# A change to a kernel

A Trainium2 kernel in raw Bass. Each change is traced through the code before it is run; then its result is given, and at the end why.

## The inputs

From the reference program:

~~~python
D_MODEL = 1024
BATCH = 1
SEQ = 1024
DEPTH = 1
D_MIX = D_MODEL
ATTN_HEADS = 8
ATTN_KV_HEADS = 2
ATTN_HEAD_DIM = 64
ATTN_GROUP = ATTN_HEADS // ATTN_KV_HEADS
WINDOW = 128
BLOCK = 128
N_BUCKETS = 32
MAX_DISTANCE = 128
GDN_HEADS = 4
GDN_HEAD_DIM = 128
CONV_K = 5
CHUNK = 64
N_DIR = 2
D_FF = 4 * D_MODEL
EPS = 1e-6
ATTN_Q = ATTN_HEADS * ATTN_HEAD_DIM
ATTN_KV = ATTN_KV_HEADS * ATTN_HEAD_DIM
GDN_W = GDN_HEADS * GDN_HEAD_DIM
D_IN = ATTN_Q + 2 * ATTN_KV + 4 * GDN_W + 2 * N_DIR * GDN_HEADS
SPLIT_POINTS = (ATTN_Q,
                ATTN_Q + ATTN_KV,
                ATTN_Q + 2 * ATTN_KV,
                ATTN_Q + 2 * ATTN_KV + 3 * GDN_W,
                ATTN_Q + 2 * ATTN_KV + 4 * GDN_W,
                ATTN_Q + 2 * ATTN_KV + 4 * GDN_W + N_DIR * GDN_HEADS)
FOX_HEADS = 8
FOX_HEAD_DIM = 64
FOX_WIDTH = FOX_HEADS * FOX_HEAD_DIM
DIFF_HEADS = 4
DIFF_QK_DIM = 64
DIFF_V_DIM = 2 * DIFF_QK_DIM
DIFF_WIDTH = DIFF_HEADS * DIFF_V_DIM
N_BRANCHES = 2
def setup_inputs(seed=0):
    out = dict(first_inputs(seed))
    for name, value in second_inputs(seed + 1).items():
        if name != "x":
            out[name + "_2"] = value
    return out
def setup_inputs(seed=0):
    import zlib
    import numpy as np
    out = dict(_drawn_inputs(seed))
    spreads = {}
    factors = {'norm_mix_w': 3.206,
     'attn_sink': 64.0,
     'gdn_norm_w': 5.08,
     'norm_ffn_w': 7.595,
     'lambda_q1_2': 64.0,
     'lambda_k1_2': 5.27,
     'lambda_q2_2': 36.08,
     'lambda_k2_2': 27.096}
    for name, (base, spread) in spreads.items():
        noise = np.random.default_rng([zlib.crc32(name.encode()), seed]).standard_normal(out[name].shape)
        drawn = base * np.exp(spread * noise) if base else spread * noise
        out[name] = __import__('jax').numpy.asarray(drawn.astype(out[name].dtype))
    for name, factor in factors.items():
        out[name] = (out[name] * factor).astype(out[name].dtype)
    return out
~~~

## The kernel

This version passes the check below. Parts that the changes do not touch are left out, as marked.

~~~python
import math
from contextlib import ExitStack
import numpy as np
import concourse.bass as bass
from concourse import mybir
ACT = mybir.ActivationFunctionType
ALU = mybir.AluOpType
F32 = mybir.dt.float32
F32R = mybir.dt.float32r
BF16 = mybir.dt.bfloat16
AX_X = mybir.AxisListType.X
P = 128
S, D = 1024, 1024
NT = S // P
KT = D // P
H8, HD = 8, 64
GH, GD = 4, 128
CONV = 5
# ... lines 19 to 25 left out
(N_ATT, N_CONV, N_Z, N_AB, N_OUT1, N_FFN, N_FOX, N_FGT, N_ZA, N_GA, N_QB, N_VB, N_ZB, N_GB, N_BR, N_OUT2, N_END) = (
    0, 6, 18, 22, 23, 31, 95, 107, 108, 112, 122, 130, 134, 138, 144, 152, 160)
# ... lines 28 to 32 left out
C_SEL = C_SIN + S
C_OH = C_SEL + H8 * P
C_ALL = C_OH + 512
V_MIX, V_FFN, V_FIN, V_PRE, V_POST, V_GDN, V_SUB, V_CONV = 0, 8, 16, 24, 32, 40, 41, 42
V_ROWS = V_CONV + 12 * CONV
# ... lines 38 to 73 left out
def build(nc, a, out):
    ctx = ExitStack()
    with ctx:
        used = []
        def sb(name, shape, dt, at):
            size = int(np.prod(shape[1:])) * (2 if dt == BF16 else 4)
            assert at * 1024 + size <= 212832, name
            used.append(name)
            return nc.alloc_sbuf_tensor_at(name, list(shape), dt, offset=16512 + int(at * 1024))
        spent = []
        def sem(name):
            return ctx.enter_context(nc.semaphore(name))
        def mixer_sem(name):
            spent.append(sem(name))
            return spent[-1]
# ... lines 89 to 91 left out
        def dram(name, shape):
            return nc.dram_tensor(name, list(shape), F32, kind="Internal").ap()
        hT = sb("hT", [P, KT, S], F32, 0)
        XAh, XAl = sb("XAh", [P, 4, S], F32R, 32), sb("XAl", [P, 4, S], F32R, 48)
        XBh, XBl = sb("XBh", [P, 4, S], F32R, 64), sb("XBl", [P, 4, S], F32R, 80)
        def xh(k):
            return (XAh if k < 4 else XBh)[:, k % 4]
        def xl(k):
            return (XAl if k < 4 else XBl)[:, k % 4]
        Wraw = sb("Wraw", [P, 2, KT, P], F32, 96)
        Wh, Wl = sb("Wh", [P, 2, KT, P], F32R, 104), sb("Wl", [P, 2, KT, P], F32R, 112)
        K0 = 120
        ident = sb("ident", [P, P], F32, K0)
        ones = sb("ones", [P, P], F32, K0 + 0.5)
        tri = sb("tri", [P, 4, P], F32, K0 + 1)
        pv = sb("pv", [P, V_ROWS], F32, K0 + 3)
        eps = sb("eps", [P, 2], F32, K0 + 3.5)
        negm = sb("negm", [P, 64], F32, K0 + 3.75)
        sums = sb("sums", [P, 64], F32, K0 + 4)
        rden = sb("rden", [P, 64], F32, K0 + 4.25)
        diagb = sb("diagb", [P, P], BF16, K0 + 4.5)
        identb = sb("identb", [P, P], BF16, K0 + 4.75)
        rows = sb("rows", [P, 32], F32, K0 + 5)
        lam = sb("lam", [P, 8], F32, K0 + 5.25)
        abT = sb("abT", [P, NT, 16], F32, K0 + 5.5)
# ... lines 117 to 120 left out
        small = sb("small", [P, 2, 64], F32, K0 + 7)
        R = 128
# ... lines 123 to 128 left out
        PS = ctx.enter_context(nc.psum_tensor("PS", [P, 8, 512], F32))
        def pair(s):
            return PS[:, 2 * s:2 * s + 2, :].rearrange("p b n -> p (b n)")
        w_in = [sem("w_in0"), sem("w_in1")]
        slot_open = sem("slot_open")
        w_ready = sem("w_ready")
        mm_done = sem("mm_done")
        ps_free = sem("ps_free")
# ... lines 137 to 141 left out
        def pairs(eng, n0, count, body):
            with eng.Fori(0, count // 2) as i:
                for s in range(2):
                    body(i * 2 + (n0 + s), i * 2 + s, (n0 + s) % 2)
        def each(n0, count, body):
            for j in range(count):
                body(n0 + j, j, (n0 + j) % 2)
# ... lines 149 to 153 left out
        def cols(w, c0, width=P):
            return w.rearrange("(k p) f -> p k f", p=P)[:, :, c0:c0 + width]
        def load_group(sp, n0, count, w, c0, loop=True):
# ... lines 157 to 200 left out
        def product(pe, n, slot, xs, x_ready=None):
# ... lines 202 to 212 left out
        model = [(k, xh(k), xl(k)) for k in range(KT)]
        half_done, half_free = sem("half_done"), sem("half_free")
# ... lines 215 to 230 left out
        def fill_quota(step, part, steps, tiles):
            at = [(2 * step + part + i) * 48 * tiles // (2 * steps) for i in range(2)]
            return at[1] - at[0]
        def fill_halves(step, steps, tiles):
            lo, hi = step * 48 * tiles // steps, (step + 1) * 48 * tiles // steps
            return range(lo // 24, hi // 24)
# ... lines 237 to 250 left out
        sq_done, sq_used, acc_done, ms_done, root_done, xn_done, xh_done, x_ready = [
            sem(x) for x in ("sq_done", "sq_used", "acc_done", "ms_done", "root_done", "xn_done", "xh_done", "x_ready")]
        def norm_act(act, r, split_out):
            for k in range(KT):
                if 8 * r + k >= 2:
                    act.wait_ge(sq_used, 8 * r + k - 1)
                act.activation(sq[:, k % 2], hT[:, k], ACT.Square).then_inc(sq_done, 1)
            act.wait_ge(ms_done, r + 1)
            act.activation(rstd[:], pair(3), ACT.Sqrt, scale=1.0 / D, bias=eps[:, 0:1]).then_inc(root_done, 1)
            if split_out is not None:
                for k in range(KT):
                    act.wait_ge(xn_done, 8 * split_out + k + 1)
                    act.activation(xh(k), xn[:, k % 2], ACT.Copy).then_inc(xh_done, 1)
        def norm_pe(pe, r):
            pe.wait_ge(acc_done, r + 1)
            for b in range(2):
                mm = pe.matmul(PS[:, 6 + b, :], ones[:], acc[:, b * 512:(b + 1) * 512], start=True, stop=True)
            mm.then_inc(ms_done, 1)
# ... lines 269 to 299 left out
        spill, x_back, store_in = sem("spill"), sem("x_back"), sem("store_in")
        x_scr = dram("x_scr", [P, KT, S])
        z_scr = dram("z_scr", [4, P, S])
        gate_scr = dram("gate_scr", [16, P, S])
        line_scr = dram("line_scr", [P, H8, 512])
# ... lines 305 to 322 left out
        def pe_phase0(pe):
# ... lines 324 to 326 left out
            for g in range(2 * KT):
                k, half, bank = g // 2, g % 2, g % 4
# ... lines 329 to 336 left out
        def act_phase0(act):
            for g in range(0, 2 * KT, 2):
                act.wait_ge(xT_done, g + 1)
                act.activation(hT[:, g // 2, 0:512], PS[:, g % 4], ACT.Copy).then_inc(xT_act, 1)
        def dve_phase0(dve):
# ... lines 342 to 345 left out
            dve.tensor_copy(pv[:], PS[:, 7, 0:V_ROWS])
            for g in range(1, 2 * KT, 2):
                dve.wait_ge(xT_done, g + 1)
                dve.tensor_copy(hT[:, g // 2, 512:1024], PS[:, g % 4]).then_inc(xT_dve, 1)
# ... lines 350 to 372 stand in the diff
                    pool.wait_ge(mm_done, j - 1)
                pool.tensor_copy(Wh[:, j % 2], Wraw[:, j % 2])
# ... lines 375 to 380 stand in the diff
            pool.wait_ge(mm_done, N_AB - 1)
            pool.tensor_copy(Wh[:, s, :, 0:16], Wraw[:, s, :, 0:16])
            pool.drain()
# ... lines 384 to 486 stand in the diff
                pe.wait_ge(w_exp, u + 1)
# ... lines 488 to 608 stand in the diff
        eg = sb("eg", [P, 5, 64], F32, 27)
        gate = sb("gate", [P, NT, 8], F32, 28.25)
        beta = sb("beta", [P, NT, 8], F32, 28.5)
# ... lines 612 to 618 stand in the diff
            "turned", "squared", "summed", "root", "khat", "v_copied", "khat_turned", "kT_copied")]
        def sp_phase3(sp):
            load_group(sp, N_OUT1, 2, a["w_out"], 0, loop=False)
# ... lines 622 to 627 stand in the diff
            return x.unsqueeze(2).to_broadcast([P, x.shape[-1], n])
        def heads(x):
            return x.rearrange("p (h c) -> p h c", c=GD)
        def pe_phase3(pe):
# ... lines 632 to 656 left out
        def act_phase3(act):
# ... lines 658 to 870 left out
        def dve_phase4(dve):
            for p in range(NP2):
# ... lines 873 to 902 left out
                for e in range(2):
# ... lines 904 to 907 left out
                    for d in range(2):
                        dve.wait_ge(d_s[d], s + 1)
                        dve.wait_ge(d_sd[d], s + 1)
                        dve.tensor_tensor(St[d][:], St[d][:], heads(bank(d, 2)), ALU.add).then_inc(d_st[d], 1)
                    dve.drain()
                    for d in range(2):
                        dve.wait_ge(d_o2[d], s + 1)
                        dve.tensor_tensor(t1[e][d][:], t1[e][d][:], heads(bank(d, 3)), ALU.add).then_inc(d_t1[d], 1)
        zT = sb("zT", [P, 4, S], F32, R)
        on = sb("on", [P, 2, 512], F32, 23)
        yg = sb("yg", [P, 2, 512], F32, R + 64)
        msq = sb("msq", [P, 2, 512], F32, R + 68)
        p_on, p_sq, p_ss, p_root, p_n, p_t, p_y, p_hi, p_lo = [mixer_sem("post_" + x) for x in (
            "scaled", "squared", "summed", "root", "normed", "turned", "gated", "hi", "lo")]
        def sp_phase5(sp):
# ... lines 923 to 928 stand in the diff
                act.activation(msq[:, t % 2], on[:, t % 2], ACT.Square).then_inc(p_sq, 1)
                act.wait_ge(p_ss, t + 1)
                act.activation(ss[:, 4 * t:4 * t + 4], ss[:, 4 * t:4 * t + 4], ACT.Sqrt, scale=1.0 / GD, bias=eps[:, 0:1]
                               ).then_inc(p_root, 1)
                act.wait_ge(p_y, t + 1)
                act.activation(XBh[:, :, t * P:(t + 1) * P], heads(yg[:, t % 2]), ACT.Copy).then_inc(p_hi, 1)
        def pe_phase5(pe):
# ... lines 936 to 940 left out
        def dve_phase5(dve):
            dve.wait_ge(z_back, 16)
            def scale(t):
# ... lines 944 to 964 left out
        def sp_phase6(sp):
# ... lines 966 to 1093 left out
        def dve_phase10(dve):
# ... lines 1095 to 1101 left out
            dve.drain()
            dve.tensor_tensor(lf[:, 1], lf[:, 0], lf[:, 1], ALU.subtract)
            dve.drain()
            dve.tensor_tensor_scan(cum[:], lf[:, 2], lf[:, 1], 0.0, ALU.mult, ALU.add)
        aS = sb("aS", [P, 2, S], F32, R + 56)
        gbuf = sb("gbuf", [P, 2, S], F32, R + 64)
# ... lines 1108 to 1112 left out
        gate_out = [late_sem("gate_out0"), late_sem("gate_out1")]
# ... lines 1114 to 1116 left out
        first_piece = [0]
        for u in range(UF):
# ... lines 1119 to 1130 stand in the diff
            def spread(h, half, p):
                if p:
                    pe.wait_ge(f_pt, p)
                if half or h:
                    pe.wait_ge(f_cbc, 2 * h + half)
                pe.matmul(PS[:, 6], sel[:, h * P:(h + 1) * P], cum[:, half * 512:(half + 1) * 512],
                          start=True, stop=True).then_inc(f_cb, 1)
            def scores(u):
# ... lines 1139 to 1148 left out
            def turn(u, c, w, spreads):
# ... lines 1150 to 1159 left out
            def values(u, c, w):
# ... lines 1161 to 1190 left out
        def act_phase11(act):
            def spread_copy(h, half):
# ... lines 1193 to 1195 left out
                act.activation(cB[:, h % 2, half * 512:(half + 1) * 512], PS[:, 6], ACT.Copy).then_inc(f_cbc, 1)
            def exps(u):
                w = (u % NT + 1) * P
                act.wait_ge(f_red, u + 1)
                act.activation(aS[:, u % 2, 0:w], aS[:, u % 2, 0:w], ACT.Exp, bias=negm[:, u:u + 1], scale=-1.0,
                               accum_out=sums[:, u:u + 1]).then_inc(f_exp, 1)
# ... lines 1202 to 1204 left out
            for u in range(UF):
                h, i = divmod(u, NT)
                for c, w in pieces(i):
                    p = first_piece[u] + c
                    if c == 0 and i in (5, 6) and h < H8 - 1:
                        spread_copy(h + 1, i - 5)
# ... lines 1211 to 1217 stand in the diff
            def maxes(u):
                h, i = divmod(u, NT)
                w = (i + 1) * P
                dve.wait_ge(f_s, u + 1)
                if i == 0:
                    dve.wait_ge(f_cbc, 2 * h + 2)
                if u >= 2:
                    dve.wait_ge(f_t, first_piece[u - 1])
                dve.tensor_tensor_reduce(aS[:, u % 2, 0:w], pair(1 + u % 2)[:, 0:w], cB[:, h % 2, 0:w], 1.0, BIG,
                                         ALU.add, ALU.min, negm[:, u:u + 1]).then_inc(f_red, 1)
            def copies(u, c, w):
                p = first_piece[u] + c
                dve.wait_ge(f_t, p + 1)
                if p >= 2:
                    dve.wait_ge(f_pv, p - 1)
                dve.tensor_copy(aPT[:, p % 2, 0:w * P], PS[:, 6, 0:w * P]).then_inc(f_pt, 1)
            def norm(h):
                us = slice(h * NT, h * NT + NT)
                dve.wait_ge(f_exp, h * NT + NT)
                dve.reciprocal(rden[:, us], sums[:, us])
                dve.drain()
                dve.wait_ge(f_pv, first_piece[h * NT + NT])
                dve.tensor_tensor(otok[:, :, h * HD:(h + 1) * HD], PS[:, 7].rearrange("p (i c) -> p i c", c=HD),
                                  bc(rden[:, us], HD), ALU.mult).then_inc(f_norm, 1)
# ... lines 1242 to 1312 left out
        def dve_phase12(dve):
# ... lines 1314 to 1318 left out
            for g in range(8):
                dst = (Qb if g < 4 else Kb)[:, g % 4]
# ... lines 1321 to 1338 left out
        def dve_phase13(dve):
# ... lines 1340 to 1344 left out
            dve.drain()
            dve.sem_inc(lam_dot, 1)
            dve.wait_ge(lam_exp, 1)
            dve.tensor_tensor(lam[:, 4:5], lam[:, 3:4], lam[:, 2:3], ALU.subtract)
            dve.drain()
# ... lines 1350 to 1357 left out
        DIFF_FILL = list(range(N_ZB, N_BR))
        def sp_phase14(sp):
            load_range(sp, N_ZB + 2, N_BR + 2)
# ... lines 1361 to 1367 stand in the diff
            def scores(u):
                h, i = divmod(u, NT)
                for m in range(2):
                    r = slice(HD * m, HD * m + HD)
# ... lines 1372 to 1378 left out
            def turn(u, c, w):
                p = first_piece[u] + c
                if c == 0:
                    pe.wait_ge(b_pd, u + 1)
                if p >= 1:
                    pe.wait_ge(b_pt, p)
                for b in range(w):
                    k = 4 * c + b
                    mm = pe.transpose(PS[:, 6, b * P:(b + 1) * P], bP[0][:, u % 2, k * P:(k + 1) * P], ident[:])
                mm.then_inc(b_t, 1)
            def values(u, c, w):
# ... lines 1390 to 1413 left out
        def act_phase14(act):
            def exps(u):
                w = (u % NT + 1) * P
                for m in range(2):
# ... lines 1418 to 1422 left out
                    act.activation(bP[m][:, u % 2, 0:w], pair(1 + m)[:, 0:w], ACT.Exp,
                                   bias=negm[:, 2 * u + m:2 * u + m + 1], scale=-1.0,
                                   accum_out=sums[:, 2 * u + m:2 * u + m + 1]).then_inc(b_exp, 1)
            exps(0)
            for u in range(UD):
                for c, w in pieces(u % NT):
                    p = first_piece[u] + c
# ... lines 1430 to 1436 stand in the diff
        def dve_phase14(dve):
            def maxes(u):
                w = (u % NT + 1) * P
                for m in range(2):
                    dve.wait_ge(b_s, 2 * u + m + 1)
                    dve.tensor_reduce(negm[:, 2 * u + m:2 * u + m + 1], pair(1 + m)[:, 0:w], AX_X, ALU.min
                                      ).then_inc(b_red, 1)
            def combine(u):
# ... lines 1445 to 1447 left out
                dve.drain()
                dve.scalar_tensor_tensor(small[:, 0, u:u + 1], rden[:, 2 * u + 1:2 * u + 2], lam[:, 5:6],
                                         sums[:, 2 * u:2 * u + 1], ALU.mult, ALU.mult)
                dve.drain()
                dve.scalar_tensor_tensor(bP[0][:, u % 2, 0:w], bP[1][:, u % 2, 0:w], small[:, 0, u:u + 1],
                                         bP[0][:, u % 2, 0:w], ALU.mult, ALU.add).then_inc(b_pd, 1)
            def copies(u, c, w):
                p = first_piece[u] + c
                dve.wait_ge(b_t, p + 1)
                if p >= 2:
                    dve.wait_ge(b_pv, p - 1)
                dve.tensor_copy(bPT[:, p % 2, 0:w * P], PS[:, 6, 0:w * P]).then_inc(b_pt, 1)
            def norm(g):
                h, half = divmod(g, 2)
                dve.wait_ge(b_pv, first_piece[4 * g + 4])
                dve.tensor_tensor(bO[:, 4 * half:4 * half + 4, h * P:(h + 1) * P], heads(PS[:, 7]),
                                  bc(rden[:, 8 * g:8 * g + 8:2], P), ALU.mult).then_inc(b_norm, 1)
# ... lines 1465 to 1592 left out
        def pe_phase20(pe):
            for g in range(2 * NT):
                t, half = divmod(g, 2)
# ... lines 1596 to 1614 left out
        def nothing(eng):
            pass
        def run(eng, phases):
            for k, phase in enumerate(phases):
                phase(eng)
                barrier(eng, k)
# ... lines 1621 to 1649 stand in the diff
_VECTORS = ("norm_mix_w", "norm_ffn_w", "norm_final_w", "g_pre_2", "g_post_2", "gdn_norm_w", "g_subln_2", "gdn_a_log",
            "gdn_dt_bias", "attn_sink", "b_forget_2", "lambda_q1_2", "lambda_k1_2", "lambda_q2_2", "lambda_k2_2")
_MATRICES = ("w_in", "conv_w", "w_out", "w_ffn_in", "w_ffn_out", "w_in_2", "w_out_2")
# ... lines 1653 to 1673 left out
~~~

## The check

Each version is built for the chip and then run in the instruction-level simulator with its race detector on. The run must end, and the outputs must be finite and agree with the reference within bounds. A version can fail by a data race, a semaphore race, a deadlock, NaN or inf, wrong values, a read of memory that it has not written, or a refusal by the build. The simulator fills memory that was never written with NaN and refuses most reads of bytes that still belong to an earlier tile. The race detector takes semaphore waits and drains, with what follows from them, as order. Queue order serves between TensorE's matmuls and transposes, except in the row-tile case below; on another engine it does not order a compute instruction's write after an earlier compute instruction's read, whatever the distance. It also counts as data races, when nothing orders them, two engines on one PSUM bank and 32-partition quadrant, reads included; two matmuls from different row tiles of one tiling mode into one bank and quadrant; and two Pool instructions in which different Q7 cores both read or both write the same 16 partitions, the cores being counted from each operand's start partition. A wait on an engine's compute instruction covers its earlier compute instructions. Most reads of SBUF or PSUM bytes last written under another tensor's name are refused, padding included.

## Change 1, to the kernel above

~~~diff
--- before.py
+++ after.py
@@ -350,23 +350,62 @@
             dve.wait_ge(par_in, N_PAR)
         Craw = sb("Craw", [P, 12, S], F32, R)
         attT = sb("attT", [P, 6, S], F32, R + 48)
-        cpad = sb("cpad", [P, S + 4], F32, R + 72)
-        conv_done, z_out = sem("conv_done"), sem("z_out")
+        cpad = [sb("cpad0", [P, S + 4], F32, R + 72), sb("cpad1", [P, S + 4], F32, 27)]
+        conv_done, z_out = sem("conv_done"), [sem("z_out0"), sem("z_out1")]
+        ab_sb, ab_t = sem("ab_copied"), sem("ab_turned")
         q_view = a["w_in"][:, 0:512].rearrange("(k p) (a j f) -> a j p k f", p=P, a=2, f=HD)
+        q_in = [sem(f"q_in{j}") for j in range(4)]
+        bias = sb("bias", [P, H8, 3 * P], F32, 0)
+        wS = sb("wS", [P, 2, 3 * P], F32, 12)
+        wPT = sb("wPT", [P, 2, 3 * P], F32, R + 76.0625)
+        wV = sb("wV", [P, NT, P], F32, 15)
+        wO = sb("wO", [P, 2, 512], F32, 19)
+        aO = sb("aO", [P, 2, 512], F32, 23)
+        onehot = sb("onehot", [33, 512], F32, R + 40)
+        relb = sb("relb", [33, H8], F32, R + 42)
+        line = sb("line", [H8, 512], F32, R + 43)
+        att_scr = dram("att_scr", [P, 4, S])
+        oh_in, relb_ok, line_ps, line_sb, line_out, bias_in = [mixer_sem(x) for x in (
+            "oh_in", "relb_ok", "line_ps", "line_sb", "line_out", "bias_in")]
+        att_out = [mixer_sem("att_out0"), mixer_sem("att_out1")]
+        wv_ps, wv_sb = mixer_sem("wv_ps"), mixer_sem("wv_sb")
+        w_s, w_red, w_exp, w_t, w_pt, w_pv, w_sink, w_esink, w_norm, w_ot, w_out = [mixer_sem("band_" + x) for x in (
+            "scores", "max", "exp", "pT", "pT_copied", "pv", "sink_less_max", "sink_exp", "normed", "oT", "copied")]
+        UW = NT * H8
+        BAND_FILL = list(range(N_CONV, N_AB + 1))
+        def band(n):
+            lo, hi = max(n - 1, 0), min(n + 2, NT)
+            return lo, hi, (lo - n + 1) * P, (hi - n + 1) * P
+        def ended_tiles(step):
+            return [m // 2 for m in fill_halves(step, UW, len(BAND_FILL)) if m % 2 == 1]
+        conv_at = {}
+        for u in range(UW):
+            for f in ended_tiles(u):
+                if f < 12:
+                    for tap in range(CONV):
+                        conv_at.setdefault(u + 1 + tap // 2, []).append((f, tap))
         def sp_phase1(sp):
             sp.dma_start(x_scr, hT[:]).then_inc(spill, 16)
+            sp.dma_start(onehot[:], a["consts"][0:33, C_OH:C_OH + 512]).then_inc(oh_in, 16)
+            sp.dma_start(relb[0:32, :], a["rel_bias"]).then_inc(oh_in, 16)
             for j in range(4):
                 if j >= 2:
                     sp.wait_ge(w_ready, j - 1)
                 for half in range(2):
                     sp.dma_start(Wraw[:, j % 2, :, half * HD:(half + 1) * HD], q_view[half, j]).then_inc(q_in[j], 16)
+            sp.wait_ge(line_sb, 1)
+            sp.dma_start(line_scr.rearrange("q h c -> h q c"), line[:].unsqueeze(1).to_broadcast([H8, P, 512])
+                         ).then_inc(line_out, 16)
             load_group(sp, N_ATT + 4, 2, a["w_in"], 512, loop=False)
+            sp.wait_ge(line_out, 16)
+            sp.wait_ge(spill, 16)
+            sp.wait_ge(x_ready, KT)
+            sp.dma_start(bias[:], bass.AP(line_scr.tensor, 127, [[H8 * 512 - 1, P], [512, H8], [1, 3 * P]])).then_inc(bias_in, 16)
             load_group(sp, N_CONV, 16, a["w_in"], QKV0)
             load_tile(sp, N_AB, N_AB % 2, cols(a["w_in"], AB0, 16)).then_inc(w_in[N_AB % 2], 16)
-        q_in = [sem(f"q_in{j}") for j in range(4)]
         def pool_phase1(pool):
-            pool.memset(cpad[:, 0:2], 0.0)
-            pool.memset(cpad[:, S + 2:S + 4], 0.0)
+            pool.memset(cpad[0][:, 0:2], 0.0)
+            pool.memset(cpad[0][:, S + 2:S + 4], 0.0)
             for j in range(4):
                 pool.wait_ge(q_in[j], 32)
                 if j >= 2:
@@ -375,6 +414,10 @@
                 pool.drain()
                 pool.tensor_tensor(Wl[:, j % 2], Wraw[:, j % 2], Wh[:, j % 2].bitcast(F32), ALU.subtract
                                    ).then_inc(w_ready, 1)
+            pool.wait_ge(spill, 16)
+            pool.wait_ge(x_ready, KT)
+            pool.memset(cpad[1][:, 0:2], 0.0)
+            pool.memset(cpad[1][:, S + 2:S + 4], 0.0)
             split(pool, 4, N_AB)
             s = N_AB % 2
             pool.wait_ge(w_in[s], landed(N_AB))
@@ -384,103 +427,29 @@
             pool.tensor_tensor(Wl[:, s, :, 0:16], Wraw[:, s, :, 0:16], Wh[:, s, :, 0:16].bitcast(F32), ALU.subtract
                                ).then_inc(w_ready, 1)
         def pe_phase1(pe):
-            norm_pe(pe, 0)
-            def body(n, j, slot):
-                product(pe, n, slot, model, (lambda k: pe.wait_ge(x_ready, k + 1)) if isinstance(n, int) and n == 0 else None)
-            each(0, 6, body)
-            pairs(pe, N_CONV, 16, body)
-            pe.wait_ge(w_ready, N_AB + 1)
-            pe.wait_ge(ps_free, N_AB)
-            s = N_AB % 2
-            for t in range(NT):
-                c = 0
-                for k in range(KT):
-                    for x, w in ((xh(k), Wh), (xl(k), Wh), (xh(k), Wl)):
-                        mm = pe.matmul(PS[:, 2 * s, t * 16:(t + 1) * 16], x[:, t * P:(t + 1) * P], w[:, s, k, 0:16],
-                                       start=(c == 0), stop=(c == 3 * KT - 1))
-                        c += 1
-            mm.then_inc(mm_done, 1)
-        def act_phase1(act):
-            norm_act(act, 0, 0)
-            act.wait_ge(spill, 16)
-            for j in range(6):
-                act.wait_ge(mm_done, j + 1)
-                act.activation(attT[:, j], pair(j % 2), ACT.Copy, scale=-0.125 if j < 4 else 1.0).then_inc(ps_free, 1)
-            for j in range(12):
-                act.wait_ge(mm_done, N_CONV + j + 1)
-                if j >= 1:
-                    act.wait_ge(conv_done, j)
-                act.activation(cpad[:, 2:S + 2], pair(j % 2), ACT.Copy).then_inc(ps_free, 1)
-                if j >= 1:
-                    act.activation(Craw[:, j - 1], Craw[:, j - 1], ACT.Silu)
-            act.wait_ge(conv_done, 12)
-            act.activation(Craw[:, 11], Craw[:, 11], ACT.Silu)
-            for j in range(4):
-                act.wait_ge(mm_done, N_Z + j + 1)
-                if j >= 1:
-                    act.wait_ge(z_out, 16 * j)
-                act.activation(cpad[:, 2:S + 2], pair(j % 2), ACT.Silu).then_inc(ps_free, 1)
-                act.wait_ge(ps_free, N_Z + j + 1)
-                act.dma_start(z_scr[j], cpad[:, 2:S + 2]).then_inc(z_out, 16)
-            act.wait_ge(z_out, 64)
-        def dve_phase1(dve):
-            norm_dve(dve, 0, V_MIX, 0)
-            for j in range(12):
-                dve.wait_ge(ps_free, N_CONV + j + 1)
-                for tap in range(CONV):
-                    w = pv[:, V_CONV + 12 * tap + j:V_CONV + 12 * tap + j + 1]
-                    x = cpad[:, tap:tap + S]
-                    if tap == 0:
-                        ins = dve.tensor_scalar(Craw[:, j], x, w, None, ALU.mult)
-                    else:
-                        dve.drain()
-                        ins = dve.scalar_tensor_tensor(Craw[:, j], x, w, Craw[:, j], ALU.mult, ALU.add)
-                ins.then_inc(conv_done, 1)
-            dve.wait_ge(mm_done, N_AB + 1)
-            dve.tensor_copy(abT[:].rearrange("p t c -> p (t c)"), PS[:, 2 * (N_AB % 2), 0:NT * 16]).then_inc(ps_free, 1)
-        bias = sb("bias", [P, H8, 3 * P], F32, 0)
-        wS, wP = sb("wS", [P, 2, 3 * P], F32, 12), sb("wP", [P, 2, 3 * P], F32, 15)
-        wPT = sb("wPT", [P, 2, 3 * P], F32, 18)
-        wV = sb("wV", [P, NT, P], F32, 21)
-        wO = sb("wO", [P, 2, 512], F32, 25)
-        onehot = sb("onehot", [33, 512], F32, 29)
-        relb = sb("relb", [33, H8], F32, 31)
-        line = sb("line", [H8, 512], F32, R + 77)
-        oh_in, relb_ok, line_ps, line_sb, line_out, bias_in = [mixer_sem(x) for x in (
-            "oh_in", "relb_ok", "line_ps", "line_sb", "line_out", "bias_in")]
-        wv_ps, wv_sb = mixer_sem("wv_ps"), mixer_sem("wv_sb")
-        w_s, w_red, w_exp, w_t, w_pt, w_pv, w_sink, w_esink, w_norm, w_ot, w_hi, w_lo = [mixer_sem("band_" + x) for x in (
-            "scores", "max", "exp", "pT", "pT_copied", "pv", "sink_less_max", "sink_exp", "normed", "oT", "hi", "lo")]
-        UW = NT * H8
-        def band(n):
-            lo, hi = max(n - 1, 0), min(n + 2, NT)
-            return lo, hi, (lo - n + 1) * P, (hi - n + 1) * P
-        def sp_phase2(sp):
-            sp.wait_ge(spill, 16)
-            sp.dma_start(onehot[:], a["consts"][0:33, C_OH:C_OH + 512]).then_inc(oh_in, 16)
-            sp.dma_start(relb[0:32, :], a["rel_bias"]).then_inc(oh_in, 16)
-            sp.wait_ge(line_sb, 1)
-            sp.dma_start(line_scr.rearrange("q h c -> h q c"), line[:].unsqueeze(1).to_broadcast([H8, P, 512])
-                         ).then_inc(line_out, 16)
-            sp.wait_ge(line_out, 16)
-            sp.dma_start(bias[:], bass.AP(line_scr.tensor, 127, [[H8 * 512 - 1, P], [512, H8], [1, 3 * P]])).then_inc(bias_in, 16)
-        def pe_phase2(pe):
             pe.wait_ge(oh_in, 32)
             pe.wait_ge(relb_ok, 1)
-            pe.matmul(PS[0:H8, 7, :], relb[:], onehot[:], start=True, stop=True).then_inc(line_ps, 1)
+            pe.matmul(PS[0:H8, 4, :], relb[:], onehot[:], start=True, stop=True).then_inc(line_ps, 1)
+            norm_pe(pe, 0)
+            each(0, 6, lambda n, j, slot: product(
+                pe, n, slot, model, (lambda k: pe.wait_ge(x_ready, k + 1)) if n == 0 else None))
+            pe.wait_ge(ps_free, 6)
             for half in range(2):
                 for t in range(4):
-                    mm = pe.transpose(PS[:, half, t * P:(t + 1) * P], attT[:, 5, (4 * half + t) * P:(4 * half + t + 1) * P],
+                    mm = pe.transpose(PS[:, 6 + half, t * P:(t + 1) * P], attT[:, 5, (4 * half + t) * P:(4 * half + t + 1) * P],
                                       ident[:])
                 mm.then_inc(wv_ps, 1)
-            pe.wait_ge(wv_sb, 2)
+            fill = fill_product(pe, BAND_FILL, 0)
+            def fill_in(step, part):
+                for _ in range(fill_quota(step, part, UW, len(BAND_FILL))):
+                    next(fill)
             def scores(u):
                 n, h = divmod(u, H8)
                 lo, hi, _, _ = band(n)
                 rows_ = slice(HD * (h // 4), HD * (h // 4) + HD)
                 if u >= 2:
                     pe.wait_ge(w_red, u - 1)
-                pe.matmul(PS[:, u % 2, 0:(hi - lo) * P], attT[rows_, h % 4, n * P:(n + 1) * P],
+                pe.matmul(PS[:, 2 + u % 2, 0:(hi - lo) * P], attT[rows_, h % 4, n * P:(n + 1) * P],
                           attT[rows_, 4, lo * P:hi * P], start=True, stop=True).then_inc(w_s, 1)
             def turn(u):
                 lo, hi, _, _ = band(u // H8)
@@ -488,121 +457,189 @@
                 if u >= 2:
                     pe.wait_ge(w_pt, u - 1)
                 for b in range(hi - lo):
-                    mm = pe.transpose(PS[:, 4 + u % 2, b * P:(b + 1) * P], wP[:, u % 2, b * P:(b + 1) * P], ident[:])
+                    mm = pe.transpose(PS[:, 4 + u % 2, b * P:(b + 1) * P], wS[:, u % 2, b * P:(b + 1) * P], ident[:])
                 mm.then_inc(w_t, 1)
             def values(u):
                 n, h = divmod(u, H8)
                 lo, hi, _, _ = band(n)
                 pe.wait_ge(w_pt, u + 1)
-                if h == 0 and n >= 2:
-                    pe.wait_ge(w_norm, n - 1)
+                if u == 0:
+                    pe.wait_ge(wv_sb, 2)
+                elif h == 0:
+                    pe.wait_ge(w_norm, n)
                 for b in range(lo, hi):
-                    mm = pe.matmul(PS[:, 6 + n % 2, h * HD:(h + 1) * HD], wPT[:, u % 2, (b - lo) * P:(b - lo + 1) * P],
+                    mm = pe.matmul(PS[:, 6, h * HD:(h + 1) * HD], wPT[:, u % 2, (b - lo) * P:(b - lo + 1) * P],
                                    wV[:, b, HD * (h // 4):HD * (h // 4) + HD], start=(b == lo), stop=(b == hi - 1))
                 mm.then_inc(w_pv, 1)
             def turn_out(n):
                 pe.wait_ge(w_norm, n + 1)
-                if n >= 2:
-                    pe.wait_ge(w_lo, n - 1)
+                if n == 0:
+                    pe.wait_ge(wv_sb, 2)
+                else:
+                    pe.wait_ge(w_out, n)
                 for k in range(4):
-                    mm = pe.transpose(PS[:, 2 + n % 2, k * P:(k + 1) * P], wO[:, n % 2, k * P:(k + 1) * P], ident[:])
+                    mm = pe.transpose(PS[:, 7, k * P:(k + 1) * P], wO[:, n % 2, k * P:(k + 1) * P], ident[:])
                 mm.then_inc(w_ot, 1)
-            for u in range(UW + 2):
-                if u < UW:
-                    scores(u)
-                if 1 <= u <= UW:
-                    turn(u - 1)
-                if u >= 2:
-                    values(u - 2)
-                if u >= 14 and (u - 14) % H8 == 0:
-                    turn_out((u - 14) // H8)
+            scores(0)
+            for u in range(UW):
+                if u + 1 < UW:
+                    scores(u + 1)
+                fill_in(u, 0)
+                turn(u)
+                fill_in(u, 1)
+                if u:
+                    values(u - 1)
+                if u % H8 == 2 and u > H8:
+                    turn_out(u // H8 - 1)
+            values(UW - 1)
+            pe.wait_ge(ab_sb, 1)
+            pe.wait_ge(w_pt, UW)
+            for t in range(NT):
+                mm = pe.transpose(PS[:, 4, t * 16:(t + 1) * 16], cpad[0][0:16, 2 + t * P:2 + (t + 1) * P], ident[0:16, 0:16])
+            mm.then_inc(ab_t, 1)
             turn_out(NT - 1)
-        def act_phase2(act):
+        def act_phase1(act):
             act.wait_ge(line_ps, 1)
-            act.activation(line[:], PS[0:H8, 7, :], ACT.Copy).then_inc(line_sb, 1)
+            act.activation(line[:], PS[0:H8, 4, :], ACT.Copy).then_inc(line_sb, 1)
+            norm_act(act, 0, 0)
+            act.wait_ge(spill, 16)
+            for j in range(6):
+                act.wait_ge(mm_done, j + 1)
+                act.activation(attT[:, j], pair(j % 2), ACT.Copy, scale=-0.125 if j < 4 else 1.0).then_inc(ps_free, 1)
             for half in range(2):
                 act.wait_ge(wv_ps, half + 1)
-                act.activation(wV[:, 4 * half:4 * half + 4], PS[:, half].rearrange("p (t c) -> p t c", c=P), ACT.Copy
+                act.activation(wV[:, 4 * half:4 * half + 4], PS[:, 6 + half].rearrange("p (t c) -> p t c", c=P), ACT.Copy
                                ).then_inc(wv_sb, 1)
-            for u in range(UW + 1):
-                if u < UW:
-                    lo, hi, _, _ = band(u // H8)
-                    act.wait_ge(w_red, u + 1)
-                    if u >= 2:
-                        act.wait_ge(w_t, u - 1)
-                    act.activation(wP[:, u % 2, 0:(hi - lo) * P], wS[:, u % 2, 0:(hi - lo) * P], ACT.Exp,
-                                   bias=negm[:, u:u + 1], scale=-1.0, accum_out=sums[:, u:u + 1]).then_inc(w_exp, 1)
-                if u >= 1 and u % 2 == 1:
-                    band_copy(act, u - 1)
-                if u % H8 == 0 and u:
-                    n = u // H8 - 1
+            def evict(m):
+                f, b = divmod(m, 2)
+                n = N_CONV + f
+                if b:
+                    act.wait_ge(mm_done, n + 1)
+                else:
+                    act.wait_ge(half_done, f + 1)
+                    if 2 <= f < 14:
+                        act.wait_ge(conv_done, f - 1)
+                    elif f >= 14:
+                        act.wait_ge(z_out[f % 2], 16 * ((f - 12) // 2))
+                rows_ = slice(0, 16 if f == 16 else P)
+                act.activation(cpad[f % 2][rows_, 2 + 512 * b:514 + 512 * b], PS[rows_, b, :],
+                               ACT.Silu if 12 <= f < 16 else ACT.Copy).then_inc(ps_free if b else half_free, 1)
+                if b and f >= 12:
+                    act.wait_ge(half_free, f + 1)
+                    act.wait_ge(ps_free, n + 1)
+                    if f < 16:
+                        act.dma_start(z_scr[f - 12], cpad[f % 2][:, 2:S + 2]).then_inc(z_out[f % 2], 16)
+                    else:
+                        act.sem_inc(ab_sb, 1)
+            def exps(u):
+                lo, hi, _, _ = band(u // H8)
+                act.wait_ge(w_red, u + 1)
+                act.activation(wS[:, u % 2, 0:(hi - lo) * P], wS[:, u % 2, 0:(hi - lo) * P], ACT.Exp,
+                               bias=negm[:, u:u + 1], scale=-1.0, accum_out=sums[:, u:u + 1]).then_inc(w_exp, 1)
+            def copy_out(n):
+                act.wait_ge(w_ot, n + 1)
+                if n >= 2:
+                    act.wait_ge(att_out[n % 2], 16 * (n // 2))
+                act.activation(aO[:, n % 2], PS[:, 7], ACT.Copy).then_inc(w_out, 1)
+                act.wait_ge(w_out, n + 1)
+                act.dma_start(att_scr[:, :, n * P:(n + 1) * P], aO[:, n % 2].rearrange("p (k c) -> p k c", c=P)
+                              ).then_inc(att_out[n % 2], 16)
+            exps(0)
+            for u in range(UW):
+                if u + 1 < UW:
+                    exps(u + 1)
+                if u % H8 == 7:
+                    n = u // H8
                     act.wait_ge(w_sink, n + 1)
                     act.activation(small[:, n % 2, 0:8], small[:, n % 2, 0:8], ACT.Exp).then_inc(w_esink, 1)
-                if u >= 16 and u % H8 == 0:
-                    out_hi(act, u // H8 - 2)
-            out_hi(act, NT - 1)
-        def out_hi(act, n):
-            act.wait_ge(w_ot, n + 1)
-            act.activation(XAh[:, :, n * P:(n + 1) * P], PS[:, 2 + n % 2].rearrange("p (k c) -> p k c", c=P), ACT.Copy
-                           ).then_inc(w_hi, 1)
-        def band_copy(eng, u):
-            lo, hi, _, _ = band(u // H8)
-            w = (hi - lo) * P
-            eng.wait_ge(w_t, u + 1)
-            if u >= 2:
-                eng.wait_ge(w_pv, u - 1)
-            if u >= 1:
-                eng.wait_ge(w_pt, u)
-            dst, src = wPT[:, u % 2, 0:w], PS[:, 4 + u % 2, 0:w]
-            ins = eng.activation(dst, src, ACT.Copy) if u % 2 == 0 else eng.tensor_copy(dst, src)
-            ins.then_inc(w_pt, 1)
-        def dve_phase2(dve):
+                if u % H8 == 3 and u > H8:
+                    copy_out(u // H8 - 1)
+                for m in fill_halves(u, UW, len(BAND_FILL)):
+                    evict(m)
+                for f, tap in conv_at.get(u - 1, []):
+                    if tap == CONV - 1:
+                        act.wait_ge(conv_done, f + 1)
+                        act.activation(Craw[:, f], Craw[:, f], ACT.Silu)
+            copy_out(NT - 1)
+            for i in range(2):
+                act.wait_ge(z_out[i], 32)
+                act.wait_ge(att_out[i], 16 * NT // 2)
+        def dve_phase1(dve):
             dve.memset(relb[32:33, :], 1.0).then_inc(relb_ok, 1)
+            norm_dve(dve, 0, V_MIX, 0)
             dve.tensor_scalar(rows[:, 24:32], rows[:, 16:24], -1.0, None, ALU.mult)
             dve.drain()
             dve.wait_ge(bias_in, 16)
-            for u in range(UW + 1):
-                if u < UW:
-                    n, h = divmod(u, H8)
-                    lo, hi, c0, c1 = band(n)
-                    dve.wait_ge(w_s, u + 1)
-                    if u >= 2:
-                        dve.wait_ge(w_exp, u - 1)
-                    dve.tensor_tensor_reduce(wS[:, u % 2, 0:(hi - lo) * P], PS[:, u % 2, 0:(hi - lo) * P],
-                                             bias[:, h, c0:c1], 1.0, rows[:, 24 + h:25 + h], ALU.add, ALU.min,
-                                             negm[:, u:u + 1]).then_inc(w_red, 1)
-                if u >= 1 and u % 2 == 0:
-                    band_copy(dve, u - 1)
+            def conv(f, tap):
+                w = pv[:, V_CONV + 12 * tap + f:V_CONV + 12 * tap + f + 1]
+                x = cpad[f % 2][:, tap:tap + S]
+                if tap == 0:
+                    dve.wait_ge(ps_free, N_CONV + f + 1)
+                    dve.wait_ge(half_free, f + 1)
+                    dve.tensor_scalar(Craw[:, f], x, w, None, ALU.mult)
+                else:
+                    dve.drain()
+                    ins = dve.scalar_tensor_tensor(Craw[:, f], x, w, Craw[:, f], ALU.mult, ALU.add)
+                    if tap == CONV - 1:
+                        ins.then_inc(conv_done, 1)
+            def maxes(u):
+                n, h = divmod(u, H8)
+                lo, hi, c0, c1 = band(n)
+                dve.wait_ge(w_s, u + 1)
+                if u >= 2:
+                    dve.wait_ge(w_t, u - 1)
+                dve.tensor_tensor_reduce(wS[:, u % 2, 0:(hi - lo) * P], PS[:, 2 + u % 2, 0:(hi - lo) * P],
+                                         bias[:, h, c0:c1], 1.0, rows[:, 24 + h:25 + h], ALU.add, ALU.min,
+                                         negm[:, u:u + 1]).then_inc(w_red, 1)
+            def copies(u):
+                lo, hi, _, _ = band(u // H8)
+                w = (hi - lo) * P
+                dve.wait_ge(w_t, u + 1)
+                if u >= 2:
+                    dve.wait_ge(w_pv, u - 1)
+                dve.tensor_copy(wPT[:, u % 2, 0:w], PS[:, 4 + u % 2, 0:w]).then_inc(w_pt, 1)
+            def sink_less_max(n):
+                us = slice(n * H8, n * H8 + H8)
+                dve.wait_ge(w_red, n * H8 + H8)
+                if n >= 2:
+                    dve.wait_ge(w_esink, n - 1)
+                dve.tensor_tensor(small[:, n % 2, 0:8], rows[:, 16:24], negm[:, us], ALU.add).then_inc(w_sink, 1)
+            def denominators(n):
+                us = slice(n * H8, n * H8 + H8)
+                dve.wait_ge(w_esink, n + 1)
+                dve.wait_ge(w_exp, n * H8 + H8)
+                dve.tensor_tensor(sums[:, us], sums[:, us], small[:, n % 2, 0:8], ALU.add)
+                dve.drain()
+                dve.reciprocal(rden[:, us], sums[:, us])
+                dve.drain()
+            def norm(n):
+                dve.wait_ge(w_pv, n * H8 + H8)
+                if n >= 2:
+                    dve.wait_ge(w_ot, n - 1)
+                dve.tensor_tensor(wO[:, n % 2].rearrange("p (h c) -> p h c", c=HD),
+                                  PS[:, 6].rearrange("p (h c) -> p h c", c=HD),
+                                  rden[:, n * H8:n * H8 + H8].unsqueeze(2).to_broadcast([P, H8, HD]), ALU.mult
+                                  ).then_inc(w_norm, 1)
+            maxes(0)
+            for u in range(UW):
+                if u + 1 < UW:
+                    maxes(u + 1)
+                if u % H8 == 7:
+                    sink_less_max(u // H8)
                 if u % H8 == 0 and u:
-                    n = u // H8 - 1
-                    us = slice(n * H8, n * H8 + H8)
-                    dve.wait_ge(w_red, u)
-                    dve.tensor_tensor(small[:, n % 2, 0:8], rows[:, 16:24], negm[:, us], ALU.add).then_inc(w_sink, 1)
-                    dve.wait_ge(w_esink, n + 1)
-                    dve.wait_ge(w_exp, u)
-                    dve.tensor_tensor(sums[:, us], sums[:, us], small[:, n % 2, 0:8], ALU.add)
-                    dve.drain()
-                    dve.reciprocal(rden[:, us], sums[:, us])
-                    dve.drain()
-                if u % H8 == 3 and u > 8:
-                    band_norm(dve, u // H8 - 1)
-                if u % H8 == 1 and u > 16:
-                    out_lo(dve, u // H8 - 2)
-            band_norm(dve, NT - 1)
-            out_lo(dve, NT - 2)
-            out_lo(dve, NT - 1)
-        def band_norm(dve, n):
-            dve.wait_ge(w_pv, n * H8 + H8)
-            if n >= 2:
-                dve.wait_ge(w_ot, n - 1)
-            dve.tensor_tensor(wO[:, n % 2].rearrange("p (h c) -> p h c", c=HD),
-                              PS[:, 6 + n % 2].rearrange("p (h c) -> p h c", c=HD),
-                              rden[:, n * H8:n * H8 + H8].unsqueeze(2).to_broadcast([P, H8, HD]), ALU.mult
-                              ).then_inc(w_norm, 1)
-        def out_lo(dve, n):
-            dve.wait_ge(w_hi, n + 1)
-            dve.tensor_tensor(XAl[:, :, n * P:(n + 1) * P], PS[:, 2 + n % 2].rearrange("p (k c) -> p k c", c=P),
-                              XAh[:, :, n * P:(n + 1) * P].bitcast(F32), ALU.subtract).then_inc(w_lo, 1)
+                    denominators(u // H8 - 1)
+                if u % H8 == 1 and u > H8:
+                    norm(u // H8 - 1)
+                taps = conv_at.get(u, [])
+                for x in taps[:1]:
+                    conv(*x)
+                copies(u)
+                for x in taps[1:]:
+                    conv(*x)
+            denominators(NT - 1)
+            norm(NT - 1)
+            dve.wait_ge(ab_t, 1)
+            dve.tensor_copy(abT[:].rearrange("p t c -> p (t c)"), PS[:, 4, 0:NT * 16])
         oacc = sb("oacc", [P, NT, 512], F32, 0)
         masks = sb("masks", [P, 2, LEVELS, P], F32, 16)
         sqt = sb("sqt", [P, 2 * 512], F32, 23)
@@ -612,7 +649,7 @@
         gt = sb("gt", [P, 3, 64], F32, 28.75)
         ktok = sb("ktok", [P, NT, 512], F32, R + 48)
         nrm = sb("nrm", [P, NT, 8], F32, 29.5)
-        mask_in, z_back = mixer_sem("mask_in"), mixer_sem("z_back")
+        mask_in, z_back, att_back = mixer_sem("mask_in"), mixer_sem("z_back"), mixer_sem("att_back")
         g_abs, g_exp, g_ln, g_sum, g_done, g_ps, g_eg = [mixer_sem("gate_" + x) for x in (
             "x", "exp", "ln", "softplus", "done", "sums", "exp_sums")]
         t_qkv, t_sq, t_ss, t_root, t_khat, t_v, t_back, t_kT = [mixer_sem("prep_" + x) for x in (
@@ -622,6 +659,8 @@
             sp.dma_start(masks[:], a["consts"][:, C_MASK:C_MASK + 2 * LEVELS * P].rearrange(
                 "p (d n c) -> p d n c", d=2, n=LEVELS)).then_inc(mask_in, 16)
             sp.wait_ge(mask_in, 16)
+            sp.dma_start(XAl[:].bitcast(F32), att_scr).then_inc(att_back, 16)
+            sp.wait_ge(att_back, 16)
         def pool_phase3(pool):
             pool.memset(oacc[:], 0.0)
         def bc(x, n):
@@ -923,6 +962,11 @@
             sp.dma_start(zT[:], z_scr.rearrange("j p t -> p j t")).then_inc(z_back, 16)
         def pool_phase5(pool):
             split(pool, N_OUT1, N_OUT1 + 2)
+            for k in range(4):
+                pool.tensor_copy(XAh[:, k], XAl[:, k].bitcast(F32))
+            pool.drain()
+            for k in range(4):
+                pool.tensor_tensor(XAl[:, k], XAl[:, k].bitcast(F32), XAh[:, k].bitcast(F32), ALU.subtract)
         def act_phase5(act):
             for t in range(NT):
                 act.wait_ge(p_on, t + 1)
@@ -1119,12 +1163,13 @@
             first_piece.append(first_piece[-1] + len(pieces(u % NT)))
         FOX_STEPS = first_piece[-1]
         FOX_FILL = list(range(N_ZA, N_QB))
+        F_FOX, F_DIFF = len(BAND_FILL), len(BAND_FILL) + len(FOX_FILL)
         def sp_phase11(sp):
             load_range(sp, N_ZA + 2, N_QB + 2)
         def pool_phase11(pool):
             split(pool, N_ZA + 2, N_QB + 2)
         def pe_phase11(pe):
-            fill = fill_product(pe, FOX_FILL, 0)
+            fill = fill_product(pe, FOX_FILL, F_FOX)
             def fill_in(step, part):
                 for _ in range(fill_quota(step, part, FOX_STEPS, len(FOX_FILL))):
                     next(fill)
@@ -1211,7 +1256,7 @@
                     if c == 0 and u + 1 < UF:
                         exps(u + 1)
                     for m in fill_halves(p, FOX_STEPS, len(FOX_FILL)):
-                        fill_evict(act, N_ZA, 0, m, gbuf, lambda j: z_scr[j] if j < 4 else gate_scr[j - 4], gate_out, 0)
+                        fill_evict(act, N_ZA, F_FOX, m, gbuf, lambda j: z_scr[j] if j < 4 else gate_scr[j - 4], gate_out, 0)
             for s in range(2):
                 act.wait_ge(gate_out[s], 8 * len(FOX_FILL))
         def dve_phase11(dve):
@@ -1361,7 +1406,7 @@
         def pool_phase14(pool):
             split(pool, N_ZB + 2, N_BR + 2)
         def pe_phase14(pe):
-            fill = fill_product(pe, DIFF_FILL, len(FOX_FILL))
+            fill = fill_product(pe, DIFF_FILL, F_DIFF)
             def fill_in(step, part):
                 for _ in range(fill_quota(step, part, DIFF_STEPS, len(DIFF_FILL))):
                     next(fill)
@@ -1430,7 +1475,7 @@
                     if c == 0 and u + 1 < UD:
                         exps(u + 1)
                     for m in fill_halves(p, DIFF_STEPS, len(DIFF_FILL)):
-                        fill_evict(act, N_ZB, len(FOX_FILL), m, gbuf,
+                        fill_evict(act, N_ZB, F_DIFF, m, gbuf,
                                    lambda j: z_scr[j] if j < 4 else gate_scr[GATES_A + j - 4], gate_out, len(FOX_FILL))
             for s in range(2):
                 act.wait_ge(gate_out[s], 8 * (len(FOX_FILL) + len(DIFF_FILL)))
@@ -1621,29 +1666,29 @@
         block = ctx.enter_context(nc.Block())
         @block.sync
         def _(sp):
-            run(sp, (sp_phase0, sp_phase1, sp_phase2, sp_phase3, nothing, sp_phase5, sp_phase6,
+            run(sp, (sp_phase0, sp_phase1, sp_phase3, nothing, sp_phase5, sp_phase6,
                       sp_phase7, nothing, sp_phase9, sp_phase10, sp_phase11, sp_phase12, sp_phase13,
                       sp_phase14, sp_phase15, nothing, sp_phase17, sp_phase18, nothing, sp_phase20))
         @block.gpsimd
         def _(pool):
-            run(pool, (nothing, pool_phase1, nothing, pool_phase3, pool_phase4, pool_phase5,
+            run(pool, (nothing, pool_phase1, pool_phase3, pool_phase4, pool_phase5,
                       pool_phase6, pool_phase7, nothing, pool_phase9, nothing, pool_phase11, pool_phase12,
                       nothing, pool_phase14, nothing, nothing, pool_phase17, pool_phase18, nothing,
                       nothing))
         @block.tensor
         def _(pe):
-            run(pe, (pe_phase0, pe_phase1, pe_phase2, pe_phase3, pe_phase4, pe_phase5, pe_phase6,
+            run(pe, (pe_phase0, pe_phase1, pe_phase3, pe_phase4, pe_phase5, pe_phase6,
                       pe_phase7, pe_phase8, pe_phase9, pe_phase10, pe_phase11, pe_phase12, pe_phase13,
                       pe_phase14, pe_phase15, nothing, pe_phase17, pe_phase18, pe_phase19, pe_phase20))
         @block.scalar
         def _(act):
-            run(act, (act_phase0, act_phase1, act_phase2, act_phase3, act_phase4, act_phase5, nothing,
+            run(act, (act_phase0, act_phase1, act_phase3, act_phase4, act_phase5, nothing,
                       act_phase7, act_phase8, act_phase9, act_phase10, act_phase11, act_phase12,
                       act_phase13, act_phase14, act_phase15, act_phase16, act_phase17, act_phase18,
                       act_phase19, act_phase20))
         @block.vector
         def _(dve):
-            run(dve, (dve_phase0, dve_phase1, dve_phase2, dve_phase3, dve_phase4, dve_phase5,
+            run(dve, (dve_phase0, dve_phase1, dve_phase3, dve_phase4, dve_phase5,
                       dve_phase6, dve_phase7, dve_phase8, dve_phase9, dve_phase10, dve_phase11,
                       dve_phase12, dve_phase13, dve_phase14, dve_phase15, dve_phase16, dve_phase17,
                       nothing, dve_phase19, dve_phase20))
~~~

### Trace

1. Hunks in order.
 - Phase 1 setup: `cpad` becomes two buffers (R+72 and 27), `z_out` two semaphores; band buffers move to 0..27, R+40..R+45 and R+76.0625; `att_scr`, `att_out`, `ab_sb`, `ab_t` and `conv_at` are new.
 - `sp_phase1`: takes in the onehot, relb, line and bias DMAs. `pool_phase1`: pads both `cpad`.
 - `pe_phase1`, `act_phase1`, `dve_phase1`: the band attention merges with the products of tiles 6..22 (`BAND_FILL`, banks 0 and 1 as evicted); scores use banks 2/3, turns 4/5, values 6, turn_out 7.
 - Phase 3: DMA of `att_scr` into `XAl`. Phase 5: Pool splits it into `XAh`/`XAl`.
 - Phases 11 and 14: fill bases become `F_FOX`=17 and `F_DIFF`=39. Run lists: phase 2 is removed on all five engines.

2. Space. R+76.0625 is 204.0625 KiB, or 208960 bytes; `wPT` takes 2*384*4=3072, giving 212032 against 212832. `cpad[0]` ends at 204800+4112=208912, below 208960. In the hT region: bias 0–12, wS 12–15, wV 15–19, wO 19–23, aO 23–27, `cpad[1]` 27–31.016. No overlap, and all inside hT's 32 KiB. `line` (171–173) and `onehot` (168–170) lie in Craw rows 10 and 11. Where the norm scratch lies is left out.

3. Is anything written over hT too soon? Bias waits `sp.wait_ge(spill, 16)` and `sp.wait_ge(x_ready, KT)`; the pad memsets of `cpad[1]` wait the same. Act writes `wV` after `spill` and `mm_done`, and product 0 waits for x_ready 1..8. DVE writes wS only after `bias_in`, which carries both waits. Act's Square reads precede the accumulation that leads to x_ready. Closed.

4. Start-up cycle? PE first waits `oh_in` 32 and `relb_ok`; SP issues both DMAs before any wait, and DVE's memset is its first instruction. Act copies `line` before the norm. SP's line wait is met, then tiles 4 and 5 load. Pool at j=2 needs mm_done 1, from product 0, which needs the norm and w_ready 1. Pool's later x_ready wait precedes only tiles 4 on, which x_ready does not need. No cycle.
 Craw rows 10/11 are written late, after `bias_in`, which follows `line_out`; PE's onehot read precedes `line_ps`. Closed.

5. PSUM at the handover. `pe.wait_ge(ps_free, 6)` frees banks 0–3 and, through act's order, banks 6 and 7 after Sqrt. The V transposes write 6 and 7; values(0) and turn_out(0) both wait `wv_sb` 2. Bank 4 held `line`: turn(0) waits `w_exp` 1 from act, later than the line copy. Closed.

6. Band buffers.
 - scores(u) on bank 2+u%2 waits `w_red` u-1, so maxes(u-2) is done. The row tile changes between h=3 and h=4, but u=4 waits w_red 3, by which u=2 on bank 2 is complete.
 - maxes(u) overwrites wS after `w_t` u-1, which is turn(u-2); act's in-place exponent is ordered through `w_exp`.
 - copies(u) waits `w_pv` u-1; turn(u) waits `w_pt` u-1.
 - values at h=0 of block n waits `w_norm` n, so norm(n-1) has read bank 6. wO waits `w_ot` n-1; bank 7 waits `w_out` n; aO waits `att_out`, 16*(n//2).
 Each is exact at n=1, 2 and 7.

7. Trips for a deadlock.
 - DVE iteration 8: denominators(0) needs w_esink 1, from act iteration 7, which needs w_sink 1 from DVE iteration 7.
 - PE step 9: values(8) needs w_norm 1, from DVE iteration 9, which needs w_pv 8 from PE step 8.
 - PE step 10: turn_out(0); act's copy_out(0) is in iteration 11.
 - End: values(63) needs w_pt 64. DVE does norm(7) before `ab_t`; PE does the ab transposes before turn_out(7), which needs w_norm 8. DVE's norm(7) needs w_ot 6, met at step 50 with turn_out(5).
 No loop.

8. Fill rate: 17*48=816 matmuls over 64 steps, 12.75 a step. The quotas telescope to (u+1)*816//64, the bound of `fill_halves`, so half 33 ends at step 63. A bank is reused one half (24 matmuls, nearly two steps) after its half ended, while act evicts in the iteration where it ended. That iteration needs only PE work of its own step or earlier. The waits inside `fill_product` are left out.

9. Convolution. Tile f ending at step u has taps 0,1 at u+1, 2,3 at u+2 and 4 at u+3. Tile 0 ends at step 3 (48/12.75), so its conv ends at 6; evict of tile 2's first half is m=4, 120/12.75, step 9, waiting `conv_done` 1. Tile 11 ends at 45, conv at 48; tile 13's first half is evicted at 50, waiting conv_done 12. Tap 0 waits `ps_free` and `half_free`, and later taps drain first. Pads of `cpad[1]` precede Pool's w_ready for tile 6 and thus every eviction. Silu in iteration u takes `conv_at.get(u - 1)`. Closed.

10. z and ab. Tiles 12..15 alternate slots; f=14 waits z_out[0] 16, f=15 z_out[1] 16, f=16 z_out[0] 32. Each DMA follows act's waits on `half_free` and `ps_free`. Does tile 22 read unwritten weights? Only columns 0:16 are new, but slot 0 holds tile 20's full columns, so rows 16..127 of the product are finite and unread: the eviction takes `slice(0, 16 ...)`. `ab_sb` follows both waits; the transposes [16,128] to [128,16] use `ident[0:16, 0:16]`, and bank 4 is free by w_pt 64. The layout t*16+c matches `abT`.

11. Counters. ps_free reaches 6+17=23, as before with DVE's increment now absent; mm_done must too, its increment being inside left-out `fill_product`. half_free reaches 17, which `F_FOX` takes; 17+22=39 is `F_DIFF`. The base is now odd. `gate_out` keeps a separate base (0 and 22), and its totals stay 11 stores per slot if slots alternate either way. `fill_evict` itself is left out.

12. Attention output. Act waits z_out 32 and att_out 64 before the barrier; the DMA to `XAl[:].bitcast(F32)` then reads finished DRAM, with no cast. aO, feature on partition and token in the free dimension, fits `att_scr[:, :, n*P:...]`. The old kernel kept this result in XAh/XAl across phases 3 and 4, so those bytes are free there. Pool rounds XAl into XAh, drains, then subtracts in place; all on 128 partitions from 0 in SBUF, so the Q7 shares agree. The products that read XA come after the phase 5 barrier.

13. Correction to step 7: `turn_out(6)` comes at step 58, and norm(7) needs w_ot 6, which is turn_out(5) at 50; both precede it. `small[:, n%2]` reuse is ordered by the drains in `denominators` and by `w_esink`. Removing phase 2 drops one entry from every run list alike.

14. Weighing. No fault was met. The riskiest new access is act's rewrite of `cpad[f % 2]` while DVE convolves the other slot, closed by `act.wait_ge(conv_done, f - 1)`; next is the write of bias over hT, closed by the spill and x_ready waits. What remains open is in `fill_product`, `fill_evict` and the norm scratch placement. The forecast is a pass.

Verdict before the run: it passes the check (chance of passing: 82 in 100).

### Result

The version passed the check. It also gave the right result on a Trainium2 chip.

## Why change 1 passed

A near version failed with a semaphore race:

~~~text
SemaphoreRace: Activation (I-11505) waits for semaphore $146 att_out >= 16, which can be met by Activation (I-11430) (incremented it to 16) and also by Activation (I-11468) (incremented it to 32): on hardware the wait may pass after either.
~~~

From that version to this one:

~~~diff
--- before.py
+++ after.py
@@ -352,5 +352,5 @@
         attT = sb("attT", [P, 6, S], F32, R + 48)
         cpad = [sb("cpad0", [P, S + 4], F32, R + 72), sb("cpad1", [P, S + 4], F32, 27)]
-        conv_done, z_out = sem("conv_done"), sem("z_out")
+        conv_done, z_out = sem("conv_done"), [sem("z_out0"), sem("z_out1")]
         ab_sb, ab_t = sem("ab_copied"), sem("ab_turned")
         q_view = a["w_in"][:, 0:512].rearrange("(k p) (a j f) -> a j p k f", p=P, a=2, f=HD)
@@ -366,6 +366,7 @@
         line = sb("line", [H8, 512], F32, R + 43)
         att_scr = dram("att_scr", [P, 4, S])
-        oh_in, relb_ok, line_ps, line_sb, line_out, bias_in, att_out = [mixer_sem(x) for x in (
-            "oh_in", "relb_ok", "line_ps", "line_sb", "line_out", "bias_in", "att_out")]
+        oh_in, relb_ok, line_ps, line_sb, line_out, bias_in = [mixer_sem(x) for x in (
+            "oh_in", "relb_ok", "line_ps", "line_sb", "line_out", "bias_in")]
+        att_out = [mixer_sem("att_out0"), mixer_sem("att_out1")]
         wv_ps, wv_sb = mixer_sem("wv_ps"), mixer_sem("wv_sb")
         w_s, w_red, w_exp, w_t, w_pt, w_pv, w_sink, w_esink, w_norm, w_ot, w_out = [mixer_sem("band_" + x) for x in (
@@ -520,5 +521,5 @@
                         act.wait_ge(conv_done, f - 1)
                     elif f >= 14:
-                        act.wait_ge(z_out, 16 * (f - 13))
+                        act.wait_ge(z_out[f % 2], 16 * ((f - 12) // 2))
                 rows_ = slice(0, 16 if f == 16 else P)
                 act.activation(cpad[f % 2][rows_, 2 + 512 * b:514 + 512 * b], PS[rows_, b, :],
@@ -528,5 +529,5 @@
                     act.wait_ge(ps_free, n + 1)
                     if f < 16:
-                        act.dma_start(z_scr[f - 12], cpad[f % 2][:, 2:S + 2]).then_inc(z_out, 16)
+                        act.dma_start(z_scr[f - 12], cpad[f % 2][:, 2:S + 2]).then_inc(z_out[f % 2], 16)
                     else:
                         act.sem_inc(ab_sb, 1)
@@ -539,9 +540,9 @@
                 act.wait_ge(w_ot, n + 1)
                 if n >= 2:
-                    act.wait_ge(att_out, 16 * (n - 1))
+                    act.wait_ge(att_out[n % 2], 16 * (n // 2))
                 act.activation(aO[:, n % 2], PS[:, 7], ACT.Copy).then_inc(w_out, 1)
                 act.wait_ge(w_out, n + 1)
                 act.dma_start(att_scr[:, :, n * P:(n + 1) * P], aO[:, n % 2].rearrange("p (k c) -> p k c", c=P)
-                              ).then_inc(att_out, 16)
+                              ).then_inc(att_out[n % 2], 16)
             exps(0)
             for u in range(UW):
@@ -561,6 +562,7 @@
                         act.activation(Craw[:, f], Craw[:, f], ACT.Silu)
             copy_out(NT - 1)
-            act.wait_ge(z_out, 64)
-            act.wait_ge(att_out, 16 * NT)
+            for i in range(2):
+                act.wait_ge(z_out[i], 32)
+                act.wait_ge(att_out[i], 16 * NT // 2)
         def dve_phase1(dve):
             dve.memset(relb[32:33, :], 1.0).then_inc(relb_ok, 1)
~~~

The easiest place to break was reuse of `aO[:, n % 2]`. Act issues `copy_out(0)` in iteration 11 and `copy_out(1)` in iteration 19. No wait for the first store's completion stands between the two, so both can be in flight when iteration 27 must overwrite slot 0.

The near version counted both on one `att_out` with `act.wait_ge(att_out, 16 * (n - 1))`. At n = 2 that waits for 16, which either store can supply. The message names that semaphore and value, the increments to 16 and 32, and the wait I-11505. In that version only `copy_out(2)` waits for 16 on `att_out`, and its first two increments come from the stores of n = 0 and 1.

The passing line `act.wait_ge(att_out[n % 2], 16 * (n // 2))` counts only that slot's stores. Each slot's next store is issued after its previous one is awaited, so a single increment can meet each wait. The single `z_out` had the same shape, tiles 12 and 13 being stored before tile 14 waits for 16; the message shown does not name it.

The message shows the race, and the Trainium skill's DMA page gives the remedy used here: one semaphore per in-flight slot, since another DMA's early engine completions can fill the count. In the older kernel one `z_out` sufficed because `act.wait_ge(z_out, 16 * j)` preceded each next store.

The trace in hindsight. The forecast was right. Steps 6 and 10 checked the deciding waits, with correct counts, but only as counts: neither asked which stores could meet a wait, so the semaphore-race risk was closed without its reason. Step 14 ranked the `cpad` rewrite first.

Step 11 is false in "17+22=39 is `F_DIFF`": `N_ZA` is 108 and `N_QB` 122, so 17+14=31; step 1's "`F_DIFF`=39" is false for the same reason. Step 11's "(0 and 22)" is 0 and 14, and its "11 stores per slot" is 7 after phase 11, from 8*14=112, and 12 after phase 14, from 8*24=192.

Steps 8 and 11 rested on the left-out `fill_product` and `fill_evict`, and step 2 left the norm scratch unplaced. The pass settles these doubts for the checker; the stated chip run gave the right result.

To carry over. When a change lets two DMA stores from alternating buffers be in flight, check for each wait which stores can supply its count, and that each increment it does not count is ordered after the wait or after the increments it counts. A semaphore for each slot, with its previous store awaited before the next, is one way to get this.
